# A change to a kernel

A Trainium2 kernel in Tile for eight cores. Each change is traced through the code before it is run; then its result is given, and at the end why.

## The inputs

From the reference program:

~~~python
D_MODEL = 1024
BATCH = 1
SEQ = 2048
DEPTH = 1
CHUNK = 64
POOL_WIDTH = D_MODEL // 2
POOL_WINDOWS = (2, 4, 8, 16)
N_POOL_GROUPS = len(POOL_WINDOWS)
POOL_GROUP = POOL_WIDTH // N_POOL_GROUPS
SB_WIDTH = D_MODEL - POOL_WIDTH
SB_HEAD_DIM = 64
SB_HEADS = SB_WIDTH // SB_HEAD_DIM
Q_BLOCK = 128
D_FF = 4 * D_MODEL
PLE_DIM = 256
IN_WIDTH = POOL_WIDTH + 3 * SB_WIDTH
EPS = 1e-6
kernel_name = "hybrid_pool_stickbreaking_block"
_drawn_inputs = setup_float32
def setup_float32(seed: int = 0) -> dict:
    key = jax.random.key(0)
    ks = jax.random.split(key, 20)
    f32 = jnp.float32
    def nrm(k, shape, fan_in):
        return jax.random.normal(k, shape, f32) * (fan_in ** -0.5)
    def gain(k, shape):
        return 1.0 + 0.05 * jax.random.normal(k, shape, f32)
    return {
        "x": jax.random.normal(ks[0], (BATCH, SEQ, D_MODEL), f32),
        "p": jax.random.normal(ks[1], (DEPTH, BATCH, SEQ, PLE_DIM), f32),
        "g_mix_pre": gain(ks[2], (DEPTH, D_MODEL)),
        "w_in": nrm(ks[3], (DEPTH, D_MODEL, IN_WIDTH), D_MODEL),
        "w_pool": nrm(ks[4], (DEPTH, N_POOL_GROUPS, POOL_GROUP, POOL_GROUP), POOL_GROUP),
        "pool_scale": gain(ks[5], (DEPTH, POOL_WIDTH)),
        "g_sb": gain(ks[6], (DEPTH, SB_WIDTH)),
        "w_out": nrm(ks[7], (DEPTH, D_MODEL, D_MODEL), D_MODEL),
        "g_mix_post": gain(ks[8], (DEPTH, D_MODEL)),
        "g_mlp_pre": gain(ks[9], (DEPTH, D_MODEL)),
        "w_up": nrm(ks[10], (DEPTH, D_MODEL, D_FF), D_MODEL),
        "w_down": nrm(ks[11], (DEPTH, D_FF, D_MODEL), D_FF),
        "g_mlp_post": gain(ks[12], (DEPTH, D_MODEL)),
        "w_ple_gate": nrm(ks[13], (DEPTH, D_MODEL, D_MODEL), D_MODEL),
        "w_ple_proj": nrm(ks[14], (DEPTH, PLE_DIM, D_MODEL), PLE_DIM),
        "g_ple": gain(ks[15], (DEPTH, D_MODEL)),
    }
def setup_float32(seed=0):
    import zlib
    import numpy as np
    out = dict(_drawn_inputs(seed))
    spreads = {}
    factors = {}
    for name, (base, spread) in spreads.items():
        noise = np.random.default_rng([zlib.crc32(name.encode()), seed]).standard_normal(out[name].shape)
        drawn = base * np.exp(spread * noise) if base else spread * noise
        out[name] = __import__('jax').numpy.asarray(drawn.astype(out[name].dtype))
    for name, factor in factors.items():
        out[name] = (out[name] * factor).astype(out[name].dtype)
    return out
def setup_inputs():
    return {k: jnp.asarray(v).astype(jnp.bfloat16) for k, v in setup_float32(0).items()}
~~~

## The kernel

This version passes the check below.

~~~python
import numpy as np
import ml_dtypes
import concourse.bass as bass
from concourse import mybir
BF = mybir.dt.bfloat16
F32 = mybir.dt.float32
AF = mybir.ActivationFunctionType
ALU = mybir.AluOpType
GROUPS = [list(range(8))]
EPS = 1e-6
WINDOWS = (2, 4, 8, 16)
def input_shard_spec():
    return {}
def _tables():
    stat = np.zeros((128, 256), np.float32)
    stat[:, :128] = np.eye(128)
    t = np.arange(128)
    stat[:, 128:] = np.where(t[None, :] < t[:, None], 0.0, -30000.0)
    i = np.arange(128)
    own = np.zeros((8, 128, 4, 128), np.float32)
    halo = np.zeros((8, 32, 2, 4, 128), np.float32)
    d = i[None, :] - i[:, None]
    hd = i[None, :] - (np.arange(16)[:, None] - 16)
    for r in range(8):
        for g, w in enumerate(WINDOWS):
            cnt = np.minimum(128 * r + i + 1, w)[None, :]
            own[r, :, g] = np.where((d >= 0) & (d < w), 1.0 / cnt, 0.0) - (d == 0)
            if r > 0:
                halo[r, :16, 0, g] = np.where(hd < w, 1.0 / w, 0.0)
            halo[r, 16:, 1, g] = np.where(hd < w, 1.0 / w, 0.0)
    bf = ml_dtypes.bfloat16
    return stat.astype(bf), own.reshape(8, 128, 512).astype(bf), halo.reshape(8, 32, 1024).astype(bf)
def kernel(tc, ins, outs):
    nc = tc.nc
    x, p, out = ins["x"], ins["p"], outs[0]
    stat_np, own_np, halo_np = _tables()
    stat_d = nc.inline_tensor(stat_np, name="stat_tab")
    own_d = nc.inline_tensor(own_np, name="own_tab")
    halo_d = nc.inline_tensor(halo_np, name="halo_tab")
    pid = nc.sync.partition_id()
    from contextlib import ExitStack
    with ExitStack() as st:
        cst = st.enter_context(tc.sbuf_pool(name="cst", bufs=1))
        wk = st.enter_context(tc.sbuf_pool(name="wk", bufs=1))
        big = st.enter_context(tc.sbuf_pool(name="big", bufs=1))
        ps = st.enter_context(tc.psum_pool(name="ps", bufs=1))
        SLOT = 8192
        def place(slot, shape, dt, name, byte=0, bufs=1):
            return big.tile(shape, dt, name=name, tag=name, bufs=bufs, offset=slot * SLOT + byte)
        def psum(shape, dt, tag):
            bufs = {"z": 2, "tr": 1, "o": 1, "acc0": 1, "acc1": 1, "mm": 2}[tag]
            return ps.tile(shape, dt, name=tag, tag=tag, bufs=bufs)
        SY = mybir.DependencyInfo(mybir.DependencyClass.Sync, mybir.DependencyReason.DATA)
        def behind(load, inst):
            tc.add_manual_dep(load.ins, inst.ins.name, SY, reason="keeps the DMA queues short for an exchange")
        mh = cst.tile([128, 8], F32, name="mh")
        zero = cst.tile([128, 1], F32, name="zero")
        nc.gpsimd.memset(zero[:], 0.0)
        nc.gpsimd.memset(mh[:], -0.5)
        warm = cst.tile([128, 1], F32, name="warm")
        nc.scalar.activation(warm[:], zero[:], AF.Sigmoid)
        xt = [cst.tile([128, 1024], BF, name=f"x{T}") for T in range(2)]
        xh = place(4, [32, 1024], BF, "xh", 6144)
        for T in range(2):
            nc.sync.dma_start(out=xt[T][:], in_=x[0, bass.ds(pid * 128 + 1024 * T, 128), :])
        stat = cst.tile([128, 256], BF, name="stat")
        nc.scalar.dma_start(out=stat[:], in_=stat_d[:, :])
        ident = stat[:, 0:128]
        dmask = stat[:, 128:256]
        grow = cst.tile([24, 128], BF, name="grow")
        nc.scalar.dma_start(out=grow[0:8, :], in_=ins["g_mix_pre"][0].rearrange("(k p) -> k p", p=128))
        nc.scalar.dma_start(out=grow[8:16, :], in_=ins["g_mlp_pre"][0].rearrange("(k p) -> k p", p=128))
        nc.scalar.dma_start(out=grow[16:20, :], in_=ins["g_sb"][0].rearrange("(k p) -> k p", p=128))
        nc.scalar.dma_start(out=grow[20:24, :], in_=ins["pool_scale"][0].rearrange("(k p) -> k p", p=128))
        w_in = ins["w_in"][0].rearrange("(k p) n -> p k n", p=128)
        w_up = ins["w_up"][0].rearrange("(k p) n -> p k n", p=128)
        w_dn = ins["w_down"][0].rearrange("(f j p) n -> f p j n", p=128, j=4)
        w_gt = ins["w_ple_gate"][0].rearrange("(k p) n -> p k n", p=128)
        win = []
        def load_win(lo, slot):
            w = place(slot, [128, 8, 512], BF, f"win{slot}")
            nc.sync.dma_start(out=w[:], in_=w_in[:, :, lo:lo + 512])
            win.append(w)
        load_win(512, 0)
        load_win(1024, 1)
        nc.sync.dma_start(out=xh[0:16, :], in_=x[0, bass.ds((pid * 128 + 2032) % 2048, 16), :])
        nc.sync.dma_start(out=xh[16:32, :], in_=x[0, bass.ds(pid * 128 + 1008, 16), :])
        load_win(1536, 2)
        load_win(0, 3)
        Mo = [place(7, [128, 512], BF, f"Mo{T}", 3072 + 1024 * T) for T in range(2)]
        Mh = place(7, [32, 2, 512], BF, "Mh", 5120)
        nc.sync.dma_start(out=Mo[0][:], in_=own_d[bass.ds(pid, 1), :, :].rearrange("o p c -> (o p) c"))
        nc.sync.dma_start(out=Mo[1][:], in_=own_d[1, :, :])
        nc.sync.dma_start(out=Mh[:].rearrange("p a b -> p (a b)"), in_=halo_d[bass.ds(pid, 1), :, :].rearrange("o p c -> (o p) c"))
        wpool = cst.tile([128, 4, 128], BF, name="wpool")
        nc.sync.dma_start(out=wpool[:], in_=ins["w_pool"][0].rearrange("g c d -> c g d"))
        pt = [place(4, [128, 256], BF, f"pt{T}", 4608 + 512 * T) for T in range(2)]
        for T in range(2):
            nc.sync.dma_start(out=pt[T][:], in_=p[0, 0, bass.ds(pid * 128 + 1024 * T, 128), :])
        wple = place(6, [128, 2, 1024], BF, "wple")
        nc.sync.dma_start(out=wple[:], in_=ins["w_ple_proj"][0].rearrange("(k p) n -> p k n", p=128))
        gbc = {}
        gbc["g_ple"] = place(6, [128, 1024], BF, "gple", 4096)
        for n in ("g_mix_post", "g_mlp_post"):
            gbc[n] = cst.tile([128, 1024], BF, name=n)
        def load_g(n, trig):
            behind(nc.sync.dma_start(out=gbc[n][:], in_=ins[n][0, :].partition_broadcast(128)), trig)
        wout = place(8, [128, 8, 1024], BF, "wout")
        def load_wout(trig):
            behind(nc.sync.dma_start(out=wout[:], in_=ins["w_out"][0].rearrange("(k p) n -> p k n", p=128)), trig)
        def load_up(fc, slot, nm="u", trig=None):
            w = place(slot, [128, 8, 512], BF, f"{nm}{fc}")
            d = nc.sync.dma_start(out=w[:], in_=w_up[:, :, fc * 512:(fc + 1) * 512])
            if trig is not None:
                behind(d, trig)
            return w
        def load_dn(fc, slot, nm="d", trig=None):
            w = place(slot, [128, 4, 1024], BF, f"{nm}{fc}")
            d = nc.sync.dma_start(out=w[:], in_=w_dn[fc])
            if trig is not None:
                behind(d, trig)
            return w
        def load_gt(n, slot, trig=None):
            w = place(slot, [128, 8, 512], BF, f"gt{n}")
            d = nc.sync.dma_start(out=w[:], in_=w_gt[:, :, n * 512:(n + 1) * 512])
            if trig is not None:
                behind(d, trig)
            return w
        rqk = [cst.tile([128, 8, 2, 128], BF, name=f"rqk{T}") for T in range(2)]
        rv = [cst.tile([128, 8, 64], BF, name=f"rv{T}") for T in range(2)]
        ro = [cst.tile([128, 8, 64], BF, name=f"ro{T}") for T in range(2)]
        def rsq(ms, w=1, scale2=None):
            rs = wk.tile([128, 8], F32, name="rs", tag="rs", bufs=6)[0:ms.shape[0], 0:w]
            nc.gpsimd.tensor_scalar(out=rs, in0=ms, scalar1=EPS, scalar2=None, op0=ALU.add)
            nc.gpsimd.tensor_tensor(out=rs, in0=rs, in1=mh[0:ms.shape[0], 0:w], op=ALU.pow)
            return rs
        def square(src, n, scale, ms):
            junk = wk.tile([128, 1024], BF, name="junk", tag="junk", bufs=1)
            nc.scalar.activation(junk[0:src.shape[0], 0:n], src, AF.Square, scale=scale, accum_out=ms)
        def msq():
            return wk.tile([128, 2], F32, name="ms", tag="ms", bufs=6)
        hnT = place(4, [128, 8, 288], BF, "hnT")
        hh = place(7, [128, 8, 32], BF, "hh", 7168)
        mqk = [place(5, [64, 8, 2, 128], BF, f"mqk{T}", 4096 * T) for T in range(2)]
        mv = [place(6, [128, 8, 64], BF, f"mv{T}", 6144 + 1024 * T) for T in range(2)]
        gT = cst.tile([128, 24], F32, name="gT")
        def norm(src, P):
            ms = msq()
            square(src, 1024, 1.0 / 32, ms[0:P, 0:1])
            rs = rsq(ms[0:P, 0:1])
            hn = wk.tile([128, 1024], BF, name="hn", tag="hn", bufs=2)
            nc.vector.tensor_scalar(out=hn[0:P, :], in0=src, scalar1=rs, scalar2=None, op0=ALU.mult)
            return hn
        def halo_T():
            dd["h"] = norm_T(hnH, 32, [])
        def halo_evac():
            nc.vector.tensor_tensor(out=hh[:], in0=dd["h"][:, :, 0:32], in1=gT[:, 0:8].unsqueeze(2).to_broadcast([128, 8, 32]), op=ALU.mult)
        def norm_T(hn, P, dst):
            tp = psum([128, 8, 128], BF, "tr")
            for k in range(8):
                nc.tensor.transpose(tp[:, k, 0:P], hn[0:P, k * 128:(k + 1) * 128], ident[0:P, 0:P])
            for (lo, n, d) in dst:
                nc.vector.tensor_tensor(out=d, in0=tp[:, :, lo:lo + n], in1=gT[:, 0:8].unsqueeze(2).to_broadcast([128, 8, n]), op=ALU.mult)
            return tp
        colA = (16, 160)
        def qk(T, c):
            c0 = colA[T]
            q4 = psum([128, 4, 128], F32, "mm")
            for h in range(4):
                for k in range(8):
                    nc.tensor.matmul(q4[:, h, :], lhsT=win[c][:, k, h * 128:(h + 1) * 128], rhs=hnT[:, k, c0:c0 + 128], start=(k == 0), stop=(k == 7))
            mv_ = mqk[T][:, :, c, :].rearrange("p (j g) t -> p g j t", g=2)
            nc.vector.tensor_copy(mv_[:, 0], q4[0:64])
            nc.scalar.copy(mv_[:, 1], q4[64:128])
        def vproj(T):
            c0 = colA[T]
            v = psum([128, 512], F32, "mm")
            for k in range(8):
                nc.tensor.matmul(v[:], lhsT=hnT[:, k, c0:c0 + 128], rhs=win[2][:, k, :], start=(k == 0), stop=(k == 7))
            nc.vector.tensor_copy(mv[T][:], v[:].rearrange("p (h c) -> p h c", h=8))
        om = [cst.tile([128, 8, 64], BF, name=f"om{T}") for T in range(2)]
        def send_qkv(cc, T, sem):
            i1 = cc.remote_dma_broadcast_einops(rqk[T][0:64].rearrange("p s c t -> p s (c t)"), mqk[T][:].rearrange("p s c t -> p s (c t)"), remote_sem=sem, rearrange="R p S f -> S p R f")
            i2 = cc.remote_dma_broadcast_einops(rv[T][:], mv[T][:], remote_sem=sem, rearrange="R p S f -> S p R f")
            cc.wait_inc(sem, i1 + i2, acquire=[rqk[T][:], rv[T][:]])
        def send_o(cc, T, sem):
            i2 = cc.remote_dma_broadcast_einops(ro[T][:], om[T][:], remote_sem=sem, rearrange="R p S f -> S p R f")
            cc.wait_inc(sem, i2, acquire=[ro[T][:]])
        class Piece:
            pass
        def attention(after):
            pieces = []
            for T in range(2):
                for r in range(8):
                    blk = Piece()
                    blk.R = blk.o = None
                    lst = [(T, r + 1)] + ([(0, 8)] if T else [])
                    for pi, (Tk, nb) in enumerate(lst):
                        q = Piece()
                        q.blk, q.T, q.r, q.Tk, q.nb = blk, T, r, Tk, nb
                        q.first, q.last = pi == 0, pi == len(lst) - 1
                        pieces.append(q)
            osm = [wk.tile([128, 8, 64], F32, name=f"os{T}", tag="os", bufs=1) for T in range(1)] * 2
            mso = [cst.tile([128, 8], F32, name=f"mso{T}") for T in range(2)]
            def Z(q):
                blk, n = q.blk, q.nb * 128
                R = q.R = wk.tile([128, 1025], F32, name="R", tag="R", bufs=4)
                if q.first:
                    nc.gpsimd.memset(R[:, n:n + 1], 1.0)
                for c0 in reversed(range(0, q.nb, 4)):
                    c1 = min(c0 + 4, q.nb)
                    z = psum([128, 512], F32, "z")
                    w = (c1 - c0) * 128
                    has = q.first and c1 == q.nb
                    nc.tensor.matmul(z[:, 0:w], lhsT=rqk[q.T][:, q.r, 0, :], rhs=rqk[q.Tk][:, c0:c1, 1, :], start=True, stop=not has)
                    if has:
                        nc.tensor.matmul(z[:, w - 128:w], lhsT=ident, rhs=dmask, start=False, stop=True)
                    nc.scalar.activation(R[:, c0 * 128:c0 * 128 + w], z[:, 0:w], AF.Sigmoid, scale=-0.125)
            def S(q):
                R, n = q.R, q.nb * 128
                if not q.first:
                    nc.vector.tensor_copy(R[:, n:n + 1], q.blk.R[:, 0:1])
                rv_ = R[:, 0:n][:, ::-1]
                nc.vector.tensor_tensor_scan(out=rv_, data0=rv_, data1=zero[:].to_broadcast([128, n]), initial=1.0 if q.first else R[:, n:n + 1], op0=ALU.mult, op1=ALU.add)
                q.blk.R = R
                q.a = wk.tile([128, 1024], BF, name="a", tag="a", bufs=4)
                nc.gpsimd.tensor_tensor(out=q.a[:, 0:n], in0=R[:, 1:n + 1], in1=R[:, 0:n], op=ALU.subtract)
            def TR(q):
                tp = psum([128, 8, 128], BF, "tr")
                for j in range(q.nb):
                    nc.tensor.transpose(tp[:, j, :], q.a[:, j * 128:(j + 1) * 128], ident)
                q.aT = wk.tile([128, 8, 128], BF, name="aT", tag="aT", bufs=2)
                nc.scalar.copy(q.aT[:, 0:q.nb, :], tp[:, 0:q.nb, :])
            def AV(q):
                blk, T, r = q.blk, q.T, q.r
                if q.first:
                    blk.o = psum([128, 64], F32, "o")
                for j in range(q.nb):
                    nc.tensor.matmul(blk.o[:], lhsT=q.aT[:, j, :], rhs=rv[q.Tk][:, j, :], start=q.first and j == 0, stop=q.last and j == q.nb - 1)
            def NO(q):
                blk, T, r = q.blk, q.T, q.r
                if q.last:
                    os_ = osm[T]
                    nc.vector.tensor_copy(os_[:, r, :], blk.o[:])
                    square(os_[:, r, :], 64, 0.125, mso[T][:, r:r + 1])
                    ends = {3: 0, 7: 4} if T == 0 else {3: 0, 6: 4, 7: 7}
                    if r in ends:
                        lo = ends[r]
                        rs = rsq(mso[T][:, lo:r + 1], r + 1 - lo)
                        nc.vector.tensor_tensor(out=om[T][:, lo:r + 1, :], in0=os_[:, lo:r + 1, :], in1=rs.unsqueeze(2).to_broadcast([128, r + 1 - lo, 64]), op=ALU.mult)
                    if r == 7:
                        after(T)
            steps, nA = [], None
            N, LA = len(pieces), 3
            for j in range(LA):
                steps.append((pieces[j].nb * 128, lambda j=j: Z(pieces[j])))
                steps.append((0, lambda j=j: S(pieces[j])))
            for i in range(N + 1):
                if i + LA < N:
                    steps.append((pieces[i + LA].nb * 128, lambda i=i: Z(pieces[i + LA])))
                if i < N:
                    steps.append((pieces[i].nb * 128, lambda i=i: TR(pieces[i])))
                if i + LA < N:
                    steps.append((0, lambda i=i: S(pieces[i + LA])))
                if i >= 1:
                    steps.append((pieces[i - 1].nb * 64, lambda i=i: AV(pieces[i - 1])))
                if i >= 2:
                    steps.append((0, lambda i=i: NO(pieces[i - 2])))
                    if pieces[i - 2].T == 0 and pieces[i - 2].r == 7:
                        nA = len(steps)
            steps.append((0, lambda: NO(pieces[N - 1])))
            return steps, nA
        ypT = cst.tile([128, 4, 256], BF, name="ypT")
        us = [place(7, [128, 512], BF, f"us{T}", 1024 * T) for T in range(2)] + [place(7, [32, 512], BF, "ush", 2048)]
        def u_proj(b):
            lo, n = ((16, 128), (160, 128), None)[b] or (0, 32)
            u = psum([128, 512], F32, "mm")
            for k in range(8):
                l = hnT[:, k, lo:lo + n] if b < 2 else hh[:, k, :]
                nc.tensor.matmul(u[0:n, :], lhsT=l, rhs=win[3][:, k, :], start=(k == 0), stop=(k == 7))
            dd["u", b] = u[0:n, :]
        def u_evac(b):
            nc.scalar.copy(us[b][:], dd["u", b])
        dd = {}
        def pool_win(T):
            d = psum([128, 4, 128], F32, "mm")
            for g in range(4):
                cs = slice(g * 128, (g + 1) * 128)
                nc.tensor.matmul(d[:, g, :], lhsT=us[T][:, cs], rhs=Mo[T][:, cs], start=True, stop=False)
                nc.tensor.matmul(d[:, g, :], lhsT=us[2][:, cs], rhs=Mh[:, T, cs], start=False, stop=True)
            dd["d", T] = d
        def pool_evac(T):
            d = dd["d", T]
            dd[T] = wk.tile([128, 4, 128], BF, name="dpool", tag="dpool", bufs=2)
            nc.vector.tensor_copy(dd[T][:], d[:])
        def pool_mm(T):
            y = psum([128, 4, 128], F32, "mm")
            for g in range(4):
                nc.tensor.matmul(y[:, g, :], lhsT=wpool[:, g, :], rhs=dd[T][:, g, :], start=True, stop=True)
            dd["y", T] = y
        def y_evac(T):
            y = dd["y", T]
            nc.vector.tensor_tensor(out=ypT[:, :, T * 128:(T + 1) * 128], in0=y[:], in1=gT[:, 20:24].unsqueeze(2).to_broadcast([128, 4, 128]), op=ALU.mult)
        H = (slice(0, 512), slice(512, 1024))
        e = [cst.tile([128, 1024], BF, name=f"e{T}") for T in range(2)]
        pTs = {}
        def ple_T(T):
            tp = psum([128, 2, 128], BF, "tr")
            for k in range(2):
                nc.tensor.transpose(tp[:, k, :], pt[T][:, k * 128:(k + 1) * 128], ident)
            dd["p", T] = tp
        def ple_T_evac(T):
            tp = dd["p", T]
            pT = place((4, 7)[T], [128, 2, 128], BF, f"pT{T}", (5632, 7680)[T])
            nc.vector.tensor_copy(pT[:], tp[:])
            pTs[T] = pT
        def ple_mm(T):
            pe = [psum([128, 512], F32, f"acc{n}") for n in range(2)]
            ms = msq()
            for n in range(2):
                for k in range(2):
                    nc.tensor.matmul(pe[n][:], lhsT=pTs[T][:, k, :], rhs=wple[:, k, H[n]], start=(k == 0), stop=(k == 1))
            dd["pe", T] = pe, ms
        def ple_sq(T):
            pe, ms = dd["pe", T]
            for n in range(2):
                square(pe[n][:], 512, 1.0 / 32, ms[:, n:n + 1])
        def ple_rs(T):
            pe, ms = dd["pe", T]
            nc.gpsimd.tensor_tensor(out=ms[:, 0:1], in0=ms[:, 0:1], in1=ms[:, 1:2], op=ALU.add)
            dd["prs", T] = rsq(ms[:, 0:1])
        def ple_e(T):
            pe, ms = dd["pe", T]
            rs = dd["prs", T]
            for n in range(2):
                nc.vector.scalar_tensor_tensor(out=e[T][:, H[n]], in0=pe[n][:], scalar=rs, in1=gbc["g_ple"][:, H[n]], op0=ALU.mult, op1=ALU.mult)
        ht = [cst.tile([128, 1024], F32, name=f"h{T}") for T in range(2)]
        srs = [cst.tile([128, 1], F32, name=f"srs{T}") for T in range(2)]
        state = [Piece(), Piece()]
        def resid(T, acc, ms, g, base, s=None):
            c = Piece()
            def r1():
                c.m1 = wk.tile([128, 1], F32, name="m1", tag="m1", bufs=4)
                nc.vector.tensor_scalar(out=c.m1[:], in0=ms[:, 1:2], scalar1=ms[:, 0:1], scalar2=1.0, op0=ALU.add, op1=ALU.mult)
                if s is not None:
                    nc.vector.tensor_scalar(out=c.m1[:], in0=c.m1[:], scalar1=s, scalar2=s, op0=ALU.mult, op1=ALU.mult)
                c.rs = rsq(c.m1[:])
            def r2():
                if s is not None:
                    rs2 = wk.tile([128, 1], F32, name="m1", tag="m1", bufs=4)
                    nc.vector.tensor_mul(rs2[:], c.rs, s)
                    c.rs = rs2[:]
                state[T].hb = wk.tile([128, 1024], BF, name="hn", tag="hn", bufs=2)
                for n in range(2):
                    tmp = wk.tile([128, 512], F32, name="tmp", tag="tmp", bufs=2)
                    nc.vector.scalar_tensor_tensor(out=tmp[:], in0=acc[n][:], scalar=c.rs, in1=gbc[g][:, H[n]], op0=ALU.mult, op1=ALU.mult)
                    nc.vector.tensor_add(ht[T][:, H[n]], tmp[:], base[:, H[n]])
            def r3():
                for n in range(2):
                    nc.scalar.copy(state[T].hb[:, H[n]], ht[T][:, H[n]])
            return r1, r2, r3
        def tpose(T, gcol=None):
            hb = state[T].hb
            hT = wk.tile([128, 8, 128], BF, name="h2T", tag="h2T", bufs=2)
            for n in range(2):
                tp = psum([128, 8, 128], BF, ("tr", "mm")[n])
                for k in range(4):
                    nc.tensor.transpose(tp[:, k, :], hb[:, (4 * n + k) * 128:(4 * n + k + 1) * 128], ident)
                ks = slice(4 * n, 4 * n + 4)
                if gcol is None:
                    if n == 0:
                        nc.scalar.copy(hT[:, ks, :], tp[:, 0:4, :])
                    else:
                        nc.vector.tensor_copy(hT[:, ks, :], tp[:, 0:4, :])
                else:
                    nc.vector.tensor_tensor(out=hT[:, ks, :], in0=tp[:, 0:4, :], in1=gT[:, gcol + 4 * n:gcol + 4 * n + 4].unsqueeze(2).to_broadcast([128, 4, 128]), op=ALU.mult)
            state[T].hT = hT
        def mix_steps(T):
            s = state[T]
            def ys():
                tp = s.tp = psum([128, 4, 128], BF, "tr")
                rof = ro[T][:].rearrange("p h c -> p (h c)")
                for k in range(4):
                    nc.tensor.transpose(tp[:, k, :], rof[:, k * 128:(k + 1) * 128], ident)
            def ys_evac():
                tp = s.tp
                s.ysT = wk.tile([128, 4, 128], BF, name="ysT", tag="ysT")
                nc.vector.tensor_tensor(out=s.ysT[:], in0=tp[:], in1=gT[:, 16:20].unsqueeze(2).to_broadcast([128, 4, 128]), op=ALU.mult)
            def half(n):
                if n == 0:
                    s.acc = [psum([128, 512], F32, (f"acc{n}", "z")[T]) for n in range(2)]
                    s.ms = msq()
                for k in range(8):
                    l = ypT[:, k, T * 128:(T + 1) * 128] if k < 4 else s.ysT[:, k - 4, :]
                    nc.tensor.matmul(s.acc[n][:], lhsT=l, rhs=wout[:, k, H[n]], start=(k == 0), stop=(k == 7))
                square(s.acc[n][:], 512, 1.0 / 32, s.ms[:, n:n + 1])
                if n == 1:
                    s.r = resid(T, s.acc, s.ms, "g_mix_post", xt[T])
            def scale():
                ms = msq()
                square(ht[T][:], 1024, 1.0 / 32, ms[:, 0:1])
                s.ms2 = ms
            def scale2():
                ms = s.ms2
                nc.gpsimd.tensor_scalar(out=srs[T][:], in0=ms[:, 0:1], scalar1=EPS, scalar2=None, op0=ALU.add)
                nc.gpsimd.tensor_tensor(out=srs[T][:], in0=srs[T][:], in1=mh[:, 1:2], op=ALU.pow)
            return [(512, ys), (800, None), (0, ys_evac), (4096, lambda: half(0)), (4096, lambda: half(1)), (1200, None), (0, lambda: s.r[0]()), (1200, None),
                    (0, lambda: s.r[1]()), (3500, None), (0, lambda: s.r[2]()), (2000, None), (0, scale), (3000, None), (0, scale2)]
        def mlp_steps(T, order, weights):
            s = state[T]
            steps = [(1024, lambda: tpose(T, 8))]
            ms_, ts_ = {}, {}
            def up(i, half):
                fc = order[i]
                wu = weights[fc][0]
                if half == 0:
                    ms_[i] = psum([128, 4, 128], F32, "mm")
                m = ms_[i]
                for j in (0, 1) if half == 0 else (2, 3):
                    for k in range(8):
                        nc.tensor.matmul(m[:, j, :], lhsT=wu[:, k, j * 128:(j + 1) * 128], rhs=s.hT[:, k, :], start=(k == 0), stop=(k == 7))
            def act(i):
                    m = ms_[i]
                    r_ = wk.tile([128, 4, 128], BF, name="relu", tag="relu", bufs=2)
                    nc.scalar.activation(r_[:], m[:], AF.Relu)
                    ts_[i] = wk.tile([128, 4, 128], BF, name="mT", tag="mT", bufs=3)
                    nc.vector.tensor_mul(ts_[i][:], r_[:], r_[:])
            def down(i, half):
                fc = order[i]
                wd = weights[fc][1]
                last = i == len(order) - 1
                if i == 0 and half == 0:
                    s.acc = [psum([128, 512], F32, f"acc{n}") for n in range(2)]
                    s.ms = msq()
                pairs = [(j, half) for j in range(4)] if last else [(j, n) for j in (2 * half, 2 * half + 1) for n in range(2)]
                for j, n in pairs:
                    nc.tensor.matmul(s.acc[n][:], lhsT=ts_[i][:, j, :], rhs=wd[:, j, H[n]], start=(i == 0 and j == 0), stop=(last and j == 3))
                if last:
                    square(s.acc[half][:], 512, 1.0 / 32, s.ms[:, half:half + 1])
                    if half == 1:
                        s.r = resid(T, s.acc, s.ms, "g_mlp_post", ht[T], s=srs[T][:])
            n = len(order)
            for i in range(n + 1):
                for half in range(2):
                    if i < n:
                        steps.append((2048, lambda i=i, half=half: up(i, half)))
                if i < n:
                    steps.append((0, lambda i=i: act(i)))
                for half in range(2):
                    if i >= 1:
                        steps.append((2048, lambda i=i, half=half: down(i - 1, half)))
            steps += [(1200, None), (0, lambda: s.r[0]()), (1200, None), (0, lambda: s.r[1]()), (3500, None), (0, lambda: s.r[2]())]
            return steps
        ob = [[cst.tile([128, 512], BF, name=f"ob0{n}") for n in range(2)], [place(12 + n, [128, 512], BF, f"ob1{n}") for n in range(2)]]
        def gate_steps(T, wg, after):
            s = state[T]
            def g_(n):
                g = psum([128, 512], F32, "mm")
                for k in range(8):
                    nc.tensor.matmul(g[:], lhsT=s.hT[:, k, :], rhs=wg[n][:, k, :], start=(k == 0), stop=(k == 7))
                gs = wk.tile([128, 512], BF, name="gs", tag="gs", bufs=2)
                nc.scalar.activation(gs[:], g[:], AF.Sigmoid)
                nc.vector.tensor_mul(gs[:], gs[:], e[T][:, H[n]])
                nc.vector.tensor_add(ob[T][n][:], gs[:], ht[T][:, H[n]])
                after(n)
            return [(1024, lambda: tpose(T)), (4096, lambda: g_(0)), (4096, lambda: g_(1))]
        def merge(*tracks):
            items = []
            for ti, (steps, lo, hi) in enumerate(tracks):
                tot = sum(c for c, _ in steps) or 1
                acc = 0
                for i, (c, f) in enumerate(steps):
                    items.append((lo + (hi - lo) * acc / tot, ti, i, f))
                    acc += c
            items.sort(key=lambda t: t[:3])
            for it in items:
                if it[3] is not None:
                    it[3]()
        E_ = mybir.EngineType
        st.enter_context(tc.manual_schedule(engines={E_.PE, E_.Activation, E_.DVE, E_.Pool, E_.SP}))
        hnA = norm(xt[0][:], 128)
        hnB = norm(xt[1][:], 128)
        for T in range(2):
            nc.gpsimd.memset(rqk[T][64:128, :, :, :], 0.0)
        gp = psum([128, 24], BF, "tr")
        nc.tensor.transpose(gp[:], grow[:], ident[0:24, 0:24])
        nc.vector.tensor_copy(gT[:], gp[:])
        norm_T(hnA, 128, [(0, 128, hnT[:, :, 16:144])])
        cm = tc.collective(replica_groups=GROUPS, sems=2, shared_outs=[rqk[0][:], rqk[1][:], rv[0][:], rv[1][:]])
        cc1 = cm.__enter__()
        qk(0, 0)
        norm_T(hnB, 128, [(0, 128, hnT[:, :, 160:288])])
        qk(0, 1)
        qk(1, 0)
        vproj(0)
        send_qkv(cc1, 0, cc1.sems[0])
        trig = cc1.last_trigger
        load_g("g_ple", trig)
        qk(1, 1)
        hnH = norm(xh[:], 32)
        vproj(1)
        send_qkv(cc1, 1, cc1.sems[1])
        trig = cc1.last_trigger
        cm.__exit__(None, None, None)
        load_g("g_mix_post", trig)
        load_g("g_mlp_post", trig)
        load_wout(trig)
        W = {}
        W[0] = (load_up(0, 10), load_dn(0, 11))
        W[1] = (load_up(1, 12), load_dn(1, 13))
        box = {}
        def open_e2():
            box["cm"] = tc.collective(replica_groups=GROUPS, sems=2, shared_outs=[ro[0][:], ro[1][:]])
            box["cc"] = box["cm"].__enter__()
        def e2(T):
            cc = box["cc"]
            send_o(cc, T, cc.sems[T])
            trig = cc.last_trigger
            if T == 0:
                W[2] = (load_up(2, 0, trig=trig), load_dn(2, 1))
                W[3] = (load_up(3, 2), load_dn(3, 3))
                W[4] = (load_up(4, 4), load_dn(4, 5))
                W[5] = (load_up(5, 6), load_dn(5, 7))
            else:
                box["trig"] = trig
                box["cm"].__exit__(None, None, None)
        steps, nA = attention(e2)
        G = (400, None)
        L = lambda f, *a: (0, lambda: f(*a))
        P = lambda c, f, *a: (c, lambda: f(*a))
        fill = [P(4096, u_proj, 0), P(512, halo_T), L(u_evac, 0), P(4096, u_proj, 1), L(halo_evac), P(512, ple_T, 0), G, L(u_evac, 1), P(4096, u_proj, 2), L(ple_T_evac, 0), P(512, ple_T, 1), G, L(u_evac, 2),
                P(2048, ple_mm, 0), L(ple_T_evac, 1), G, P(1024, pool_win, 0), L(ple_sq, 0), G, P(1024, pool_win, 1), L(pool_evac, 0), L(ple_rs, 0), G, L(pool_evac, 1), P(512, pool_mm, 0), L(ple_e, 0), P(512, pool_mm, 1), G,
                P(2048, ple_mm, 1), L(y_evac, 0), L(ple_sq, 1), G, L(y_evac, 1), L(ple_rs, 1), G, G, L(ple_e, 1)]
        merge((steps[:nA], 0, 1), (fill, 0, 0.9), ([(0, open_e2)], 0.7, 0.7))
        def late(k):
            if k == "u6":
                W[6] = (load_up(6, 10), load_dn(6, 11))
            elif k == "u7":
                W[7] = (load_up(7, 12), load_dn(7, 13))
        m_ = mlp_steps(0, list(range(8)), W)
        m_.insert(1 + 3 + 5, (0, lambda: late("u6")))
        m_.insert(1 + 3 + 5 + 1 + 5, (0, lambda: late("u7")))
        tailA = mix_steps(0)
        tailB = mix_steps(1)
        merge((steps[nA:], 0, 1), (tailA, 0.12, 0.27), (m_, 0.27, 1.28), (tailB, 1.1, 1.28))
        wg = [load_gt(n, n, trig=box["trig"]) for n in range(2)]
        gA = gate_steps(0, wg, lambda n: None)
        WB = dict(W)
        WB[0] = (load_up(0, 8, "ru"), load_dn(0, 9, "rd"))
        mB = mlp_steps(1, [7, 6, 5, 4, 3, 0, 1, 2], WB)
        def run(lst):
            for c, f in lst:
                if f is not None:
                    f()
        cut = 1 + 3 + 5
        run(mB[:1 + 3 + 3])
        run(gA)
        run(mB[1 + 3 + 3:cut])
        WB[1] = (load_up(1, 12, "ru"), load_dn(1, 13, "rd"))
        run(mB[cut:cut + 5])
        WB[2] = (load_up(2, 10, "ru"), load_dn(2, 11, "rd"))
        run(mB[cut + 5:cut + 20])
        gat = [[place(4, [128, 8, 512], BF, "gatA0"), place(5, [128, 8, 512], BF, "gatA1")], [place(6, [128, 8, 512], BF, "gatB0"), place(7, [128, 8, 512], BF, "gatB1")]]
        def send_out(cc, T, n, sem):
            i2 = cc.remote_dma_broadcast_einops(gat[T][n][:], ob[T][n][:], remote_sem=sem, repeat="R p f -> S p R f")
            cc.wait_inc(sem, i2, acquire=[gat[T][n][:]])
            nc.sync.dma_start(out=out[0, T * 1024:(T + 1) * 1024, H[n]].rearrange("(r p) c -> p r c", p=128), in_=gat[T][n][:])
        with tc.collective(replica_groups=GROUPS, sems=4, shared_outs=[gat[T][n][:] for T in range(2) for n in range(2)]) as cc:
            for n in range(2):
                send_out(cc, 0, n, cc.sems[n])
            run(mB[cut + 20:])
            run(gate_steps(1, wg, lambda n: send_out(cc, 1, n, cc.sems[2 + n])))
~~~

## The check

Each version is built for the chip and then run in the instruction-level simulator with its race detector on. The run must end, and the outputs must be finite and agree with the reference within bounds. A version can fail by a data race, a semaphore race, a deadlock, NaN or inf, wrong values, a read of memory that it has not written, or a refusal by the build. The simulator fills memory that was never written with NaN and refuses most reads of bytes that still belong to an earlier tile. Tile gives a tile its slot at its first write; tiles of one tag take their slots in the order in which the code first writes them, while other ready work may be reordered; a deadlock over slots is found when the kernel is built.

## Change 1, to the kernel above

~~~diff
--- before.py
+++ after.py
@@ -231,44 +231,55 @@
                     nc.tensor.transpose(tp[:, j, :], q.a[:, j * 128:(j + 1) * 128], ident)
                 q.aT = wk.tile([128, 8, 128], BF, name="aT", tag="aT", bufs=2)
                 nc.scalar.copy(q.aT[:, 0:q.nb, :], tp[:, 0:q.nb, :])
+            ends = ({3: 0, 7: 4}, {3: 0, 6: 4, 7: 7})
+            cur = {}
             def AV(q):
-                blk, T, r = q.blk, q.T, q.r
-                if q.first:
-                    blk.o = psum([128, 64], F32, "o")
+                T, r = q.T, q.r
+                if q.first and (r == 0 or r - 1 in ends[T]):
+                    cur["o"] = psum([128, 4, 64], F32, "o")
+                    cur["lo"] = r
+                o, lo = cur["o"], cur["lo"]
                 for j in range(q.nb):
-                    nc.tensor.matmul(blk.o[:], lhsT=q.aT[:, j, :], rhs=rv[q.Tk][:, j, :], start=q.first and j == 0, stop=q.last and j == q.nb - 1)
-            def NO(q):
-                blk, T, r = q.blk, q.T, q.r
-                if q.last:
-                    os_ = osm[T]
-                    nc.vector.tensor_copy(os_[:, r, :], blk.o[:])
-                    square(os_[:, r, :], 64, 0.125, mso[T][:, r:r + 1])
-                    ends = {3: 0, 7: 4} if T == 0 else {3: 0, 6: 4, 7: 7}
-                    if r in ends:
-                        lo = ends[r]
-                        rs = rsq(mso[T][:, lo:r + 1], r + 1 - lo)
-                        nc.vector.tensor_tensor(out=om[T][:, lo:r + 1, :], in0=os_[:, lo:r + 1, :], in1=rs.unsqueeze(2).to_broadcast([128, r + 1 - lo, 64]), op=ALU.mult)
-                    if r == 7:
-                        after(T)
+                    nc.tensor.matmul(o[:, r - lo, :], lhsT=q.aT[:, j, :], rhs=rv[q.Tk][:, j, :], start=q.first and j == 0, stop=q.last and j == q.nb - 1)
+                q.o = o
+            def batch(q):
+                return q.last and q.r in ends[q.T]
+            def N1(q):
+                lo, hi = ends[q.T][q.r], q.r + 1
+                nc.vector.tensor_copy(osm[q.T][:, lo:hi, :], q.o[:, 0:hi - lo, :])
+            def N2(q):
+                for r in range(ends[q.T][q.r], q.r + 1):
+                    square(osm[q.T][:, r, :], 64, 0.125, mso[q.T][:, r:r + 1])
+            def N3(q):
+                lo, hi = ends[q.T][q.r], q.r + 1
+                q.rs = rsq(mso[q.T][:, lo:hi], hi - lo)
+            def N4(q):
+                lo, hi = ends[q.T][q.r], q.r + 1
+                nc.vector.tensor_tensor(out=om[q.T][:, lo:hi, :], in0=osm[q.T][:, lo:hi, :], in1=q.rs.unsqueeze(2).to_broadcast([128, hi - lo, 64]), op=ALU.mult)
+                if q.r == 7:
+                    after(q.T)
             steps, nA = [], None
             N, LA = len(pieces), 3
+            def add(cost, f, i):
+                if 0 <= i < N:
+                    steps.append((cost * pieces[i].nb, lambda: f(pieces[i])))
+            def late(f, i):
+                if 0 <= i < N and batch(pieces[i]):
+                    steps.append((0, lambda: f(pieces[i])))
             for j in range(LA):
-                steps.append((pieces[j].nb * 128, lambda j=j: Z(pieces[j])))
-                steps.append((0, lambda j=j: S(pieces[j])))
-            for i in range(N + 1):
-                if i + LA < N:
-                    steps.append((pieces[i + LA].nb * 128, lambda i=i: Z(pieces[i + LA])))
-                if i < N:
-                    steps.append((pieces[i].nb * 128, lambda i=i: TR(pieces[i])))
-                if i + LA < N:
-                    steps.append((0, lambda i=i: S(pieces[i + LA])))
-                if i >= 1:
-                    steps.append((pieces[i - 1].nb * 64, lambda i=i: AV(pieces[i - 1])))
-                if i >= 2:
-                    steps.append((0, lambda i=i: NO(pieces[i - 2])))
-                    if pieces[i - 2].T == 0 and pieces[i - 2].r == 7:
-                        nA = len(steps)
-            steps.append((0, lambda: NO(pieces[N - 1])))
+                add(128, Z, j)
+                add(0, S, j)
+            for i in range(N + 2):
+                add(128, Z, i + LA)
+                late(N2, i - 2)
+                add(128, TR, i)
+                late(N3, i - 2)
+                add(0, S, i + LA)
+                late(N4, i - 2)
+                if 0 <= i - 2 and pieces[i - 2].T == 0 and pieces[i - 2].r == 7:
+                    nA = len(steps)
+                add(64, AV, i - 1)
+                late(N1, i - 1)
             return steps, nA
         ypT = cst.tile([128, 4, 256], BF, name="ypT")
         us = [place(7, [128, 512], BF, f"us{T}", 1024 * T) for T in range(2)] + [place(7, [32, 512], BF, "ush", 2048)]
~~~

### Trace

1. The diff, hunk by hunk.
 - `ends` and `cur` become locals of `attention`.
 - `AV` now writes `psum([128, 4, 64], F32, "o")` (1024 bytes per partition, one bank, tag `o`, bufs 1), column `r - lo`, instead of a `[128, 64]` tile per block.
 - `NO` is split into `N1` (DVE, PSUM to `osm`), `N2` (ACT squares into `mso`), `N3` (Pool `rsq`) and `N4` (DVE multiply into `om`, then `after`).
 - The step builder gets `add` and `late`. The loop runs `range(N + 2)`, `N1(i-1)` follows `AV(i-1)`, and `nA` is taken before `AV(i-1)`.

2. Does a later `start=True` in the shared `o` bank spoil an earlier row? The Trainium skill's PSUM page says that a `first_mm` matmul clears the written bits of the whole 2 KiB bank on the quadrants it writes, but no data. For T=0 each row is one piece. For T=1 the pieces (1, r+1) and (0, 8) of a row are consecutive in `AV`, so row r has received its last matmul before row r+1 issues its start. The sums stay intact.

3. Do tile changes match the batches? For T=0 new tiles come at r = 0, 4. For T=1 they come at r = 0, 4, 7, since `r - 1 in ends[T]` holds for 3 and 6. `lo` equals the `ends` values 0, 4 and 0, 4, 7. The widest batch has 4 rows, which fits the tile. `N1` for T=1, r=6 reads `q.o[:, 0:3, :]`, which is written by r = 4, 5, 6.

4. Does the loop reach the end? N = 24. `N1(23)` falls at i=24, and `N2`, `N3`, `N4` of 23 fall at i=25, the last trip. `pieces[i - 2]` reaches 23. `add` and `late` bind their own arguments, so closures do not drift. The inner `late` is local to `attention`.

5. Is each operand written first? `N2` in trip i reads `osm` that `N1` wrote in trip i-1. `N3` reads `mso` after those squares, and `N4` follows it. GpSimd touches only SBUF here, so the bar on PSUM operands is met.

6. Which waits moved? The old `NO(i-2)` stood after `AV(i-1)` and read the output of `AV(i-2)`, issued one trip earlier. The new `N1(i-1)` reads the output of `AV(i-1)`, issued after `TR(i)` on PE. So DVE now waits for PE work that lies behind `TR(i)`. `TR(i)` takes the `tr` slot, which has bufs 1 and is shared with `halo_T` and `ple_T`. Can a `tr` tile of the fill track be open across this point? The merge positions decide.

7. Track A positions, in units of 64 cost: Z and TR cost 2·nb and AV costs nb, with nb = 1..8 for pieces 0..7, then 1, 8, 2, 8, 3.
 - Prologue ends at 12; trips 0 to 3 end at 22, 37, 57, 82.
 - Trip 3: `Z(6)` at 57, `TR(3)` at 71, `S(6)` and `AV(2)` at 79.
 - Trip 4: `Z(7)` at 82, `TR(4)` at 98, `S(7)` and `AV(3)` at 108, `N1(3)` at 112.
 - Trips 5 to 9 end at 131, 167, 194, 220, 242. The total is 242, as `nA` stands after `N4(7)`.

8. Fill track, in raw cost: total 12288 + 1536 + 3600 (nine `G`) + 4096 + 2048 + 1024 = 24592, scaled to 0.9.
 - `halo_T` starts at 4096, position 0.150; `halo_evac` at 8704, position 0.3185.
 - `ple_T(0)` starts at 8704, position 0.3185.
 - `ple_T_evac(0)` starts at 13712, position 0.502.
 Track A on the same scale: `TR(2)` 0.202, `TR(3)` 0.293, `TR(4)` 98/242 = 0.405, `AV(3)` 0.446, `N1(3)` 112/242 = 0.463.

9. First open interval, `halo_T` to `halo_evac`: `TR(2)` on PE must wait for `halo_evac`. DVE has `S(5)` (0.227) ahead of `halo_evac`. `S(5)` needs only `Z(5)`, issued at 0.153 before `TR(2)` on PE and on ACT. No `N1` stands there, so the interval drains.

10. Second open interval, `ple_T(0)` to `ple_T_evac(0)`. Issue orders are:
 - PE: `ple_T(0)` (0.3185), `AV(2)`, `Z(7)`, `u_proj(2)`, `TR(4)` (0.405), `AV(3)` (0.446).
 - DVE: `S(6)`, `S(7)` (0.446), `N1(3)` (0.463), `ple_T_evac(0)` (0.502).
 Piece 3 is T=0, r=3, `last`, and 3 is a key of `ends[0]`, so `batch` is true and `N1(3)` exists.

11. The waits: `TR(4)` first writes a new `tr` tile. With `"tr": 1` it needs the tile of `ple_T(0)` released, and the last reader of that tile is `nc.vector.tensor_copy(pT[:], tp[:])` in `ple_T_evac(0)`. That copy stands behind `nc.vector.tensor_copy(osm[q.T][:, lo:hi, :], q.o[:, 0:hi - lo, :])` on DVE. This copy needs the matmuls of `AV(3)`, which stand behind `TR(4)` on PE. The ring is TR(4) → ple_T_evac(0) → N1(3) → AV(3) → TR(4).

12. Can an engine step around the ring? `tc.manual_schedule(engines={E_.PE, E_.Activation, E_.DVE, E_.Pool, E_.SP})` covers both engines, so the written order is taken as the issue order. The skill's TensorE page says that DVE is strict FIFO and that PE pulls only LDWEIGHTS ahead, with matmuls in program order. A transpose is a matmul there. `AV(3)` cannot pass `TR(4)`, nor the evacuation pass `N1(3)`.

13. Did the old order hold this ring? At the same point DVE ran `NO(2)`, which needs `AV(2)` at 0.326, issued before `TR(4)`. So `ple_T_evac(0)` was reached and `TR(4)` released. The one-trip-earlier read creates the ring.

14. Remaining places. `N1(7)` at 220 follows all fill `tr` tiles. `o` at r=4 waits for `N1(3)`, issued before `AV(4)`. `open_e2` at 0.7 precedes `after(0)` at 1.0. The second merge comes later and cannot rescue the first.

15. Weighing: accumulation, indices and loop ends hold. The ring of step 11 depends on no timing, only on merge positions with a wide margin (0.405 < 0.463 < 0.502). The forecast is a deadlock over the `tr` slot, likely found while the kernel is built. The only doubt is whether the manual schedule might let DVE reorder the two copies.

Verdict before the run: it deadlocks (chance of passing: 6 in 100).

### Result

The version deadlocked.

~~~text
concourse.bass_interp.DeadlockException: Deadlock detected!
Tile tr_570 (needed by I-571, InstMatmult from kernel.py::231) is waiting for a slot of tag 'tr' (without tag= or offset=, a tile's tag is its name) of pool 'ps' (bufs=1); all of that tag's slots are held by tr_542.
If the tiles on a line above must be live at the same time, raise bufs= for their tag or give some of them another tag.
Core 0, ins I-572, InstMatmult from kernel.py::231 deadlocked waiting for instruction I-571, InstMatmult from kernel.py::231 to start in instruction I-572
Core 0, ins I-573, InstMatmult from kernel.py::231 deadlocked waiting for instruction I-572, InstMatmult from kernel.py::231 to start in instruction I-573
Core 0, ins I-575, InstMatmult from kernel.py::231 deadlocked waiting for instruction I-574, InstMatmult from kernels/tile_own_3
~~~

## Trying a fix

Step 11 found this ring: I-571 at line 231 is the first transpose of `TR(4)`, and tr_542, likely the tile of `ple_T(0)`, holds the only `tr` slot. Moving `ple_T_evac(0)` before `u_proj(2)` releases it before `TR(4)` and keeps the batching; the cut tail decides nothing.

~~~diff
--- before.py
+++ after.py
@@ -540,5 +540,5 @@
         L = lambda f, *a: (0, lambda: f(*a))
         P = lambda c, f, *a: (c, lambda: f(*a))
-        fill = [P(4096, u_proj, 0), P(512, halo_T), L(u_evac, 0), P(4096, u_proj, 1), L(halo_evac), P(512, ple_T, 0), G, L(u_evac, 1), P(4096, u_proj, 2), L(ple_T_evac, 0), P(512, ple_T, 1), G, L(u_evac, 2),
+        fill = [P(4096, u_proj, 0), P(512, halo_T), L(u_evac, 0), P(4096, u_proj, 1), L(halo_evac), P(512, ple_T, 0), G, L(u_evac, 1), L(ple_T_evac, 0), P(4096, u_proj, 2), P(512, ple_T, 1), G, L(u_evac, 2),
                 P(2048, ple_mm, 0), L(ple_T_evac, 1), G, P(1024, pool_win, 0), L(ple_sq, 0), G, P(1024, pool_win, 1), L(pool_evac, 0), L(ple_rs, 0), G, L(pool_evac, 1), P(512, pool_mm, 0), L(ple_e, 0), P(512, pool_mm, 1), G,
                 P(2048, ple_mm, 1), L(y_evac, 0), L(ple_sq, 1), G, L(y_evac, 1), L(ple_rs, 1), G, G, L(ple_e, 1)]
~~~

`ple_T_evac(0)` moves from 0.502 to 0.352, before `TR(4)` at 0.405 and `N1(3)` at 0.463. `TR(6)` at 0.607 still lies inside the `ple_T(1)` interval, 0.502 to 0.610, but no `N1` does. The `ys` interval of the second merge, 0.12 to 0.130, is clear of `N1(15)` at 0.484. `pT0`, bytes 5632 to 6144 of slot 4, overlaps neither `hnT` nor `pt`. The remaining risk is a hidden fault in the untested batching, which seems small. Chance of passing: 90 in 100.

The patched version passed the check.

The run confirms that the patched order builds and that the batched `N1` to `N4` path gives accepted values; it was not run on a chip. The patch cures the fault and gives up the placing of `u_proj(2)` between `ple_T(0)` and its evacuation. It adds no wait to the code. The `halo_T` and `ple_T(1)` intervals still hold a `TR` and are safe by position alone, so a batch end moved into one could bring a ring back.

## Why change 1 failed

The rule, from the code: tag `tr` has one slot, so a `TR` cannot start its tile before the previous `tr` tile's last reader is done. If that reader stands on its engine behind work that waits for matmuls queued after the `TR`, nothing can move. Before the change, the DVE work ahead of the evacuation, `NO(2)`, needed only `AV(2)`, which PE issued before `TR(4)`.

On a chip. The build stops while the instructions are being ordered, so no program exists and nothing reaches a chip.

The trace in hindsight. No correction to the trace is needed. Steps 6, 10 and 11 decided it, and the merge positions they rest on hold when recounted: track total 242, fill total 24592 with nine `G`. Steps 2 to 5, on accumulation, batches, loop end and operands, agree with the pass of the patched version, which keeps all of that code.

Step 12 took the written order as the issue order from the name `manual_schedule`, whose definition is not printed. The deadlock, and the pass once one entry of the fill list had moved, fit that reading and settle step 15's doubt for this case.

To carry over. When an instruction in a manually ordered schedule is changed or moved so that its engine waits for work issued later on another engine, check each tag whose slots can all be held at that point: list what the freeing engine must run before the last read of the held tile, and whether any of that waits for work queued behind the next taker of the slot.
